# Start-up of the first chunk: projecting in two column halves, with extra transpose banks and the first weight splits moved to GpSimd

A Trainium2 kernel in raw Bass, reviewed for correctness before it was run.

## The reference

~~~python
import jax, jax.numpy as jnp
from jax import lax
import numpy as np
D_MODEL = 1024
BATCH = 1
SEQ = 2048
DEPTH = 1
D_MIX = D_MODEL
D_POOL = D_MIX // 2
POOL_WINDOWS = (2, 4, 8, 16)
N_POOL_GROUPS = len(POOL_WINDOWS)
POOL_GROUP = D_POOL // N_POOL_GROUPS
D_CONV = D_MIX - D_POOL
CONV_WIDTH = 3
D_PROJ = D_POOL + 3 * D_CONV
N_EXPERTS = 16
N_EXPERT_GROUPS = 4
EXPERTS_PER_GROUP = N_EXPERTS // N_EXPERT_GROUPS
TOP_K = 2
D_EXPERT = D_MODEL // 2
EXPERT_BLOCK = 128
ALPHA = float((2 * DEPTH) ** 0.25)
BETA = float((8 * DEPTH) ** -0.25)
LN_EPS = 1e-5
kernel_name = "hybrid_pool_conv_grouped_moe_deepnorm"
def layer_norm(x, g, b):
    xf = x.astype(jnp.float32)
    mu = jnp.mean(xf, axis=-1, keepdims=True)
    xc = xf - mu
    var = jnp.mean(xc * xc, axis=-1, keepdims=True)
    return (xc * lax.rsqrt(var + LN_EPS) * g + b).astype(x.dtype)
def causal_multiscale_pool(v, pool_w, pool_scale):
    bsz, s, _ = v.shape
    vf = v.astype(jnp.float32)
    csum = jnp.cumsum(vf, axis=1)
    n_avail = jnp.arange(1, s + 1, dtype=jnp.float32)
    outs = []
    for g, win in enumerate(POOL_WINDOWS):
        sl = slice(g * POOL_GROUP, (g + 1) * POOL_GROUP)
        cg = csum[..., sl]
        prev = jnp.pad(cg, ((0, 0), (win, 0), (0, 0)))[:, :s]
        mean = (cg - prev) / jnp.minimum(n_avail, float(win))[None, :, None]
        outs.append(mean - vf[..., sl])
    pooled = jnp.stack(outs, axis=2).astype(v.dtype)
    mixed = jnp.einsum("bsgc,gcd->bsgd", pooled, pool_w).reshape(bsz, s, D_POOL)
    return mixed * pool_scale
def gated_short_conv(gate_b, gate_c, u, conv_w, conv_b):
    z = gate_c * u
    y = lax.conv_general_dilated(
        z, conv_w[:, None, :], window_strides=(1,), padding=[(CONV_WIDTH - 1, 0)],
        dimension_numbers=("NWC", "WIO", "NWC"), feature_group_count=D_CONV)
    return gate_b * (y + conv_b)
def hybrid_mixer(h, w_in, pool_w, pool_scale, conv_w, conv_b, w_out):
    proj = h @ w_in
    v = proj[..., :D_POOL]
    gb = proj[..., D_POOL:D_POOL + D_CONV]
    gc = proj[..., D_POOL + D_CONV:D_POOL + 2 * D_CONV]
    u = proj[..., D_POOL + 2 * D_CONV:]
    pool_out = causal_multiscale_pool(v, pool_w, pool_scale)
    conv_out = gated_short_conv(gb, gc, u, conv_w, conv_b)
    return jnp.concatenate([pool_out, conv_out], axis=-1) @ w_out
def grouped_moe(x, w_router, router_bias, w1, w3, w2):
    t, d = x.shape
    probs = jax.nn.softmax((x @ w_router).astype(jnp.float32), axis=-1)
    sel = probs + router_bias.astype(jnp.float32)
    grp_score = lax.top_k(sel.reshape(t, N_EXPERT_GROUPS, EXPERTS_PER_GROUP), 2)[0].sum(-1)
    gidx = jnp.argmax(grp_score, axis=-1)
    gmask = jnp.arange(N_EXPERT_GROUPS)[None, :] == gidx[:, None]
    emask = jnp.repeat(gmask, EXPERTS_PER_GROUP, axis=1)
    _, eidx = lax.top_k(jnp.where(emask, sel, -jnp.inf), TOP_K)
    gate = jnp.take_along_axis(probs, eidx, axis=-1)
    gate = gate / jnp.sum(gate, axis=-1, keepdims=True)
    m = t * TOP_K
    flat_e = eidx.reshape(m).astype(jnp.int32)
    flat_tok = jnp.arange(m, dtype=jnp.int32) // TOP_K
    order = jnp.argsort(flat_e, stable=True)
    e_sorted = flat_e[order]
    counts = jnp.bincount(flat_e, length=N_EXPERTS)
    starts = jnp.cumsum(counts) - counts
    padded = ((counts + EXPERT_BLOCK - 1) // EXPERT_BLOCK) * EXPERT_BLOCK
    pend = jnp.cumsum(padded)
    pstarts = pend - padded
    rank = jnp.arange(m, dtype=jnp.int32) - starts[e_sorted]
    dest_sorted = (pstarts[e_sorted] + rank).astype(jnp.int32)
    dest = jnp.zeros((m,), jnp.int32).at[order].set(dest_sorted)
    n_rows = ((m + EXPERT_BLOCK - 1) // EXPERT_BLOCK + N_EXPERTS) * EXPERT_BLOCK
    n_blocks = n_rows // EXPERT_BLOCK
    xbuf = jnp.zeros((n_rows, d), x.dtype).at[dest].set(x[flat_tok])
    blk_start = jnp.arange(n_blocks, dtype=jnp.int32) * EXPERT_BLOCK
    blk_e = jnp.minimum(jnp.searchsorted(pend, blk_start, side="right"), N_EXPERTS - 1)
    def expert_block(args):
        xb, e = args
        hid = jax.nn.silu(xb @ w1[e]) * (xb @ w3[e])
        return hid @ w2[e]
    ybuf = lax.map(expert_block, (xbuf.reshape(n_blocks, EXPERT_BLOCK, d), blk_e))
    ybuf = ybuf.reshape(n_rows, d)
    y = ybuf[dest].reshape(t, TOP_K, d) * gate[..., None].astype(x.dtype)
    return jnp.sum(y, axis=1)
def setup_inputs(seed: int = 0) -> dict:
    key = jax.random.key(seed)
    ks = jax.random.split(key, 20)
    f32 = jnp.float32
    nrm = lambda k, shape: jax.random.normal(k, shape, f32)
    return {
        "x": nrm(ks[0], (BATCH, SEQ, D_MODEL)),
        "ln_in_g": 1.0 + 0.02 * nrm(ks[1], (D_MODEL,)),
        "ln_in_b": 0.02 * nrm(ks[2], (D_MODEL,)),
        "w_in": nrm(ks[3], (DEPTH, D_MODEL, D_PROJ)) * D_MODEL ** -0.5,
        "pool_w": nrm(ks[4], (DEPTH, N_POOL_GROUPS, POOL_GROUP, POOL_GROUP)) * POOL_GROUP ** -0.5,
        "pool_scale": 1.0 + 0.1 * nrm(ks[5], (DEPTH, D_POOL)),
        "conv_w": nrm(ks[6], (DEPTH, CONV_WIDTH, D_CONV)) * CONV_WIDTH ** -0.5,
        "conv_b": 0.02 * nrm(ks[7], (DEPTH, D_CONV)),
        "w_out": nrm(ks[8], (DEPTH, D_MIX, D_MODEL)) * (D_MIX ** -0.5 * BETA),
        "ln1_g": 1.0 + 0.02 * nrm(ks[9], (DEPTH, D_MODEL)),
        "ln1_b": 0.02 * nrm(ks[10], (DEPTH, D_MODEL)),
        "w_router": nrm(ks[11], (D_MODEL, N_EXPERTS)) * D_MODEL ** -0.5,
        "router_bias": 0.01 * nrm(ks[12], (N_EXPERTS,)),
        "exp_w1": nrm(ks[13], (DEPTH, N_EXPERTS, D_MODEL, D_EXPERT)) * D_MODEL ** -0.5,
        "exp_w3": nrm(ks[14], (DEPTH, N_EXPERTS, D_MODEL, D_EXPERT)) * D_MODEL ** -0.5,
        "exp_w2": nrm(ks[15], (DEPTH, N_EXPERTS, D_EXPERT, D_MODEL)) * (D_EXPERT ** -0.5 * BETA),
        "ln2_g": 1.0 + 0.02 * nrm(ks[16], (DEPTH, D_MODEL)),
        "ln2_b": 0.02 * nrm(ks[17], (DEPTH, D_MODEL)),
    }
def reference(x, ln_in_g, ln_in_b, w_in, pool_w, pool_scale, conv_w, conv_b, w_out,
              ln1_g, ln1_b, w_router, router_bias, exp_w1, exp_w3, exp_w2, ln2_g, ln2_b):
    bsz, s, d = x.shape
    h = layer_norm(x, ln_in_g, ln_in_b)
    for l in range(DEPTH):
        mix = hybrid_mixer(h, w_in[l], pool_w[l], pool_scale[l], conv_w[l], conv_b[l], w_out[l])
        h = layer_norm(ALPHA * h + mix, ln1_g[l], ln1_b[l])
        ffn = grouped_moe(h.reshape(bsz * s, d), w_router, router_bias,
                          exp_w1[l], exp_w3[l], exp_w2[l]).reshape(bsz, s, d)
        h = layer_norm(ALPHA * h + ffn, ln2_g[l], ln2_b[l])
    return h
_drawn_inputs = setup_inputs
def setup_inputs(seed=0):
    import zlib
    import numpy as np
    out = dict(_drawn_inputs(seed))
    spreads = {}
    factors = {}
    for name, (base, spread) in spreads.items():
        noise = np.random.default_rng([zlib.crc32(name.encode()), seed]).standard_normal(out[name].shape)
        drawn = base * np.exp(spread * noise) if base else spread * noise
        out[name] = __import__('jax').numpy.asarray(drawn.astype(out[name].dtype))
    for name, factor in factors.items():
        out[name] = (out[name] * factor).astype(out[name].dtype)
    return out
~~~

## The kernel before

This version passed the check below.

Parts that the change does not touch are left out, as marked.

~~~python
from contextlib import ExitStack
import numpy as np
import concourse.bass as bass
import concourse.mybir as mybir
F32 = mybir.dt.float32
F32R = mybir.dt.float32r
I32 = mybir.dt.int32
U32 = mybir.dt.uint32
ACT = mybir.ActivationFunctionType
ALU = mybir.AluOpType
AX = mybir.AxisListType
P = 128
SEQ = 2048
D = 1024
KT = D // P
CHUNK = 512
NCH = SEQ // CHUNK
TPC = CHUNK // P
NT = SEQ // P
WINDOWS = (2, 4, 8, 16)
NG = len(WINDOWS)
HIST = 16
CONV_W = 3
NE = 16
NEG = 4
EPG = NE // NEG
DE = 512
FT = DE // P
ALPHA = float(2.0 ** 0.25)
EPS = 1e-5
UNIT = 2048
RING = 8
RING1 = 4
CU = 12
EU = 6
MU = NCH * CU
NB = 48
NBP = NB + 1
HOT_T = NT // 2
OOB = 65536.0
BIG = 1.0e30
DVE_PER_CHUNK = 62
ALIGN = 128
# ... lines 44 to 61 left out
def build(nc, x, ln_in_g, ln_in_b, w_in, pool_w, pool_scale, conv_w, conv_b, w_out, ln1_g, ln1_b,
          w_router, router_bias, exp_w1, exp_w3, exp_w2, ln2_g, ln2_b, out):
    h0_dram = nc.dram_tensor("h0_scratch", (SEQ, D), F32).ap()
    h1_dram = nc.dram_tensor("h1_scratch", (SEQ, D), F32).ap()
    sum_dram = nc.dram_tensor("sum_scratch", (SEQ, D), F32).ap()
# ... lines 67 to 72 left out
    with ExitStack() as ctx:
        def sb(name, shape, dt=F32):
            return ctx.enter_context(nc.sbuf_tensor(name, shape, dt))
        def sem(name):
            return ctx.enter_context(nc.semaphore(name))
# ... lines 78 to 94 left out
        ARENA = 15488
# ... lines 96 to 98 left out
        LOW = ARENA - (EU - 2) * UNIT
# ... lines 100 to 139 left out
        NTE = [P, NT, NE]
# ... lines 141 to 199 left out
        fstats = e("fstats", [P, 2, 6])
        fmv = e("fmv", [P, NT, 2])
        fve = e("fve", [P, NT])
        frstd = e("frstd", [P, NT])
        stage_x = Place(arena_at + 4 * LOW, arena_at + 4 * ARENA)("stage_x", [P, EU - 2, UNIT])
        def staged(j):
            return stage[:, j:j + 1, :] if j < 2 else stage_x[:, (j - 1) % 4:(j - 1) % 4 + 1, :]
        e = Place(arena_at + 4 * LOW, arena_at + 4 * ARENA)
        g_2 = e("g_2", [P, D])
        b_2 = e("b_2", [P, D])
        f_rows = Place(ring_hi_end - 4 * RING * UNIT, ring_hi_end)("f_rows", [P, NT, D])
        acc = [ctx.enter_context(nc.psum_tensor(f"acc{i}", [P, 512], F32)) for i in range(4)]
        aux = ctx.enter_context(nc.psum_tensor("aux", [P, 512], F32))
        tp = [ctx.enter_context(nc.psum_tensor(f"tp{i}", [P, 4, P], F32)) for i in range(2)]
        logits = ctx.enter_context(nc.psum_tensor("logits", [P, 512], F32))
        last_banks = [tp, [a[:].rearrange("p (q t) -> p q t", t=P) for a in acc[0:2]]]
        ht_v = [a[:, RING1:RING1 + 2, :].rearrange("p u (k t) -> p (u k) t", t=CHUNK) for a in (ring_hi, ring_lo)]
        mix_v = [a[:, RING1 + 2:RING, :].rearrange("p u (k t) -> p (u k) t", t=CHUNK) for a in (ring_hi, ring_lo)]
        s_gin = sem("ln_in_loaded")
        s_const = sem("const_loaded")
        s_cset = sem("const_set")
        s_pw = sem("pool_w_split")
        s_stage = [sem(f"stage{j}_in") for j in range(EU)]
        s_hi = sem("unit_hi")
        s_lo = sem("unit_lo")
        s_used = sem("unit_used")
        s_ehi = [sem(f"{n}_hi") for n in ("w1", "w3", "w2")]
        s_elo = [sem(f"{n}_lo") for n in ("w1", "w3", "w2")]
        s_x0 = [sem(f"x_first{t}") for t in range(TPC)]
        s_x = [sem("x_in0"), sem("x_in1")]
        s_h = sem("h_rows")
# ... lines 231 to 301 left out
        N_CONST = 7
        @block.sync
        def _(sp):
# ... lines 305 to 315 left out
            def x_first(t):
                sp.dma_start(hres[:, t, :], x_rows[t * P:(t + 1) * P, :]).then_inc(s_x0[t], 16)
            x_first(0)
            sp.dma_start(g_in[:], bc(ln_in_g)).then_inc(s_gin, 16)
            sp.dma_start(b_in[:], bc(ln_in_b)).then_inc(s_gin, 16)
            x_first(1)
            for j in range(CU):
                if j >= 2:
                    sp.wait_ge(s_lo, j - 1)
                load_mixer(j)
                if j < 2:
                    x_first(j + 2)
            with sp.Fori(1, NCH) as c:
                for j in range(CU):
                    sp.wait_ge(s_lo, c * CU + j - 1)
                    load_mixer(j)
            def load_expert(ex, j):
# ... lines 333 to 337 left out
            for j in range(EU):
                if j < 2:
                    sp.wait_ge(s_lo, MU - 1 + j)
                elif j == 2:
                    sp.wait_ge(s_mix, 2 * NCH * NG)
# ... lines 343 to 354 left out
            sp.wait_ge(s_allput, 1)
            for t in range(NT):
                sp.dma_start(f_rows[:, t, :], sum_dram[t * P:(t + 1) * P, :]).then_inc(s_fh[t], 16)
            for t in range(NT):
                sp.wait_ge(s_fo, t + 1)
                sp.dma_start(out_rows[t * P:(t + 1) * P, :], f_rows[:, t, :]).then_inc(s_store, 16)
            sp.wait_ge(s_store, 16 * NT)
        @block.tensor
        def _(pe):
            def three(dst, w_hi, w_lo, x_hi, x_lo, start, stop):
                nc.tensor.matmul(dst, w_hi, x_hi, start=start, stop=False)
                nc.tensor.matmul(dst, w_hi, x_lo, start=False, stop=False)
                return nc.tensor.matmul(dst, w_lo, x_hi, start=False, stop=stop)
            def unit_cols(slot, lo, n):
                return [a[:, slot, lo:lo + n] for a in (ring_hi, ring_lo)]
            def section(slot, which, bank):
                for k in range(KT):
                    w = unit_cols(slot, (2 * k + which) * P, P)
                    mm = three(acc[bank][:], *w, ht_v[0][:, k, :], ht_v[1][:, k, :], k == 0, k == KT - 1)
                return mm
            def transpose_tile(rows, sem_out):
                for b in range(2):
                    for q in range(4):
                        k = 4 * b + q
                        mm = nc.tensor.transpose(tp[b][:, q, :], rows[:, k * P:(k + 1) * P], ident[:])
                    mm.then_inc(sem_out, 1)
            def tr_tile(c, t):
                pe.wait_ge(s_h, c * TPC + t + 1)
                if not (isinstance(c, int) and c == 0 and t == 0):
                    pe.wait_ge(s_trlo, (c * TPC + t) * 2)
                if t == 0 and not (isinstance(c, int) and c <= 1):
                    pe.wait_ge(s_h1tc, (c - 1) * TPC * 2)
                transpose_tile(hres[:, t, :] if isinstance(c, int) and c == 0 else hrow[:, t % 2, :], s_tr)
            def pool_map(c, g):
                if isinstance(c, int) and c == 0 and g == 0:
                    pe.wait_ge(s_pw, 2)
                    pe.wait_ge(s_const, 16 * N_CONST)
                pe.wait_ge(s_polo, c * NG + g + 1)
                if not (isinstance(c, int) and c == 0 and g == 0):
                    pe.wait_ge(s_mix, (c * NG + g) * 2)
                three(aux[:], pw_hi[:, g, :], pw_lo[:, g, :], mix_v[0][:, g, :], mix_v[1][:, g, :], True, True)\
                    .then_inc(s_pm, 1)
            def h1_tile(c, t):
                pe.wait_ge(s_h1, c * TPC + t + 1)
                if t >= 1:
                    pe.wait_ge(s_h1tc, (c * TPC + t) * 2)
                transpose_tile(hres[:, t, :], s_h1t)
            def route_tile(c, t):
                pe.wait_ge(s_h1tc, (c * TPC + t + 1) * 2)
                tile = (c * TPC + t)
                dst = logits[:, bass.ds(tile * NE, NE)]
                for k in range(KT):
                    mm = nc.tensor.matmul(dst, h1t[:, k, :], wr[:, k, :], start=(k == 0), stop=(k == KT - 1))
                mm.then_inc(s_log, 1)
            LAST = NCH - 1
            def chunk(c, first, last):
                for j in range(8):
                    g = j // 2
                    pe.wait_ge(s_lo, c * CU + j + 1)
                    if j == 0:
                        pe.wait_ge(s_trlo, (c + 1) * TPC * 2)
                    slot = j % RING1
                    for which in range(2):
                        sct = (j % 2) * 2 + which
                        if g == 0 and not first:
                            pe.wait_ge(s_res, c * 2 * TPC - TPC + sct + 1)
                        if g > 0:
                            pe.wait_ge(s_free[sct], c * NG + g)
                        section(slot, which, sct).then_inc(s_sec[sct], 1)
                    if j % 2 == 0 and g > 0:
                        pool_map(c, g - 1)
                    if not first:
                        if 3 <= j < 7:
                            route_tile(c - 1, j - 3)
                        if 2 <= j < 6:
                            h1_tile(c - 1, j - 2)
                def half(j, t, n, b):
# ... lines 432 to 437 left out
                    if b == 1:
                        mm.then_inc(s_out, 1)
                    return mm
                for j in range(8, 10 if last else CU):
# ... lines 442 to 446 left out
                    if j == 9:
                        pe.wait_ge(s_mix, (c * NG + 4) * 2)
                    pe.wait_ge(s_lo, c * CU + j + 1)
                    for t in range(TPC):
                        if j == 8:
                            pe.wait_ge(s_free[t], (c + 1) * NG)
                        if j == 10:
                            pe.wait_ge(s_res, c * 2 * TPC + t + 1)
                        mm = half(j, t, n, b)
                        if j == 8 and t == 1:
                            pool_map(c, 3)
                    if b == 0:
                        mm.then_inc(s_used, 1)
                    if not last and j < CU - 1:
                        tr_tile(c + 1, j - 7)
                if last:
                    pe.wait_ge(s_lo, c * CU + CU)
                    for t in range(TPC):
                        pe.wait_ge(s_res, c * 2 * TPC + t + 1)
                        half(10, t, 1, 0)
                        half(11, t, 1, 1)
            pe.wait_ge(s_cset, 1)
            for t in range(TPC):
                tr_tile(0, t)
            chunk(0, True, False)
            with pe.Fori(1, NCH - 1) as c:
                chunk(c, False, False)
            chunk(LAST, False, True)
            def h1_last(t):
                pe.wait_ge(s_h1, LAST * TPC + t + 1)
                if t < 2:
                    pe.wait_ge(s_res, NCH * 2 * TPC)
                else:
                    pe.wait_ge(s_h1tc, (LAST * TPC + t - 1) * 2)
                for b in range(2):
                    for q in range(4):
                        k = 4 * b + q
                        mm = nc.tensor.transpose(last_banks[t % 2][b][:, q, :], hres[:, t, k * P:(k + 1) * P], ident[:])
                    mm.then_inc(s_h1t, 1)
            def route_last(t):
                pe.wait_ge(s_h1tc, (LAST * TPC + t + 1) * 2)
                tile = LAST * TPC + t
                for k in range(KT):
                    mm = nc.tensor.matmul(logits[:, tile * NE:(tile + 1) * NE], (h1t, h1t_b)[t % 2][:, k, :], wr[:, k, :],
                                          start=(k == 0), stop=(k == KT - 1))
                mm.then_inc(s_log, 1)
            h1_last(0)
            for t in range(TPC):
# ... lines 495 to 500 left out
            nc.tensor.matmul(acc[0][:, 0:256], upper[:], flat, start=True, stop=True)
            nc.tensor.matmul(acc[1][:, 0:256], ones[:], flat, start=True, stop=True).then_inc(s_pre, 1)
            for k in range(2):
                for t in range(NT):
                    if t % HOT_T == 0:
                        pe.wait_ge(s_hot, 2 * k + t // HOT_T + 1)
                    mm = nc.tensor.matmul(acc[2][:, 0:2 * NBP], hot_r[:, k, t, :],
                                          hot_b[:, k, t].rearrange("p v b -> p (v b)"),
                                          start=k == 0 and t == 0, stop=k == 1 and t == NT - 1)
            mm.then_inc(s_lst, 1)
            def x_tile(b):
                pe.wait_ge(s_gat, b * 16 + 16)
                if not (isinstance(b, int) and b == 0):
                    pe.wait_ge(s_xtlo, b * 2)
                transpose_tile(xg[:], s_xt)
            def up(e_of, which, used):
                for h in range(2):
                    pe.wait_ge(s_elo[which], e_of * 2 + h + 1)
                    for q in range(4):
                        k = 4 * h + q
                        xs = unit_cols(2 * which + h, q * 512, 512)
                        mm = three(acc[which][:], xt_hi[:, k, :], xt_lo[:, k, :], *xs,
                                   k == 0, k == KT - 1)
                mm.then_inc(used, 1)
            def down(e_of):
                for h in range(2):
                    pe.wait_ge(s_elo[2], e_of * 2 + h + 1)
                    for q in range(2):
                        k = 2 * h + q
                        for n in range(2):
                            xs = unit_cols(4 + h, q * 1024 + n * 512, 512)
                            mm = three(acc[2 + n][:], ht_hi[:, k, :], ht_lo[:, k, :], *xs,
                                       k == 0, k == FT - 1)
                mm.then_inc(s_w2, 1)
            def hid_tile(b):
                pe.wait_ge(s_hid, b + 1)
                if not (isinstance(b, int) and b == 0):
                    pe.wait_ge(s_htlo, b)
                for q in range(FT):
                    mm = nc.tensor.transpose(aux[:, q * P:(q + 1) * P], hid[:, q * P:(q + 1) * P], ident[:])
                mm.then_inc(s_htr, 1)
            pe.wait_ge(s_tab, 1)
            nb = pe.value_load(nblocks[0:1, 0:1], min_val=NE, max_val=NB)
# ... lines 544 to 567 left out
        def _(act):
            def split_hi(slot_in, landed, slot):
                act.wait_ge(s_stage[slot_in], landed)
                nc.scalar.copy(ring_hi[:, slot:slot + 1, :], staged(slot_in)).then_inc(s_hi, 1)
            def split_hi_expert(ex, j):
                act.wait_ge(s_stage[j], (ex + 1) * 16 + (MU // 2 * 32 if j < 2 else 0))
                nc.scalar.copy(ring_hi[:, j:j + 1, :], staged(j)).then_inc(s_ehi[j // 2], 1)
            def unit_ahead(c, j, last):
                ja = j + RING1 - 1
                if ja >= CU and last:
                    return
                slot_in = ja % 2
                landed = (c * (CU // 2) + (ja // 2) + 1) * 32
                if not (isinstance(c, int) and c == 0 and j == 0):
                    if j == 0:
                        act.wait_ge(s_out, c * 2 * TPC)
                    elif j < 9:
                        q = (j - 1) // 2
                        act.wait_ge(s_sec[3 if (j - 1) % 2 else 1], c * NG + q + 1)
                    elif j == 10:
                        act.wait_ge(s_out, c * 2 * TPC + TPC)
                    else:
                        act.wait_ge(s_used, c * 2 + (1 if j == 9 else 2))
                split_hi(slot_in, landed, ja % RING1)
            def tr_hi(c, t):
                for b in range(2):
                    act.wait_ge(s_tr, (c * TPC + t) * 2 + b + 1)
                    nc.scalar.copy(ht_v[0][:, 4 * b:4 * b + 4, t * P:(t + 1) * P], tp[b][:]).then_inc(s_trhi, 1)
            def pool_mix_hi(c, g):
                act.wait_ge(s_pm, c * NG + g + 1)
                nc.scalar.activation(mix_v[0][:, g, :], aux[:], ACT.Copy, scale=ps[:, g:g + 1]).then_inc(s_pmhi, 1)
            def conv_mix_hi(c, g):
                act.wait_ge(s_cv, c * NG + g + 1)
                nc.scalar.copy(mix_v[0][:, NG + g, :], cacc[:]).then_inc(s_cvhi, 1)
            def h1t_copy(c, t):
                for b in range(2):
                    act.wait_ge(s_h1t, (c * TPC + t) * 2 + b + 1)
                    nc.scalar.copy(h1t[:, 4 * b:4 * b + 4, :], tp[b][:]).then_inc(s_h1tc, 1)
            def alpha_h1(c, t):
                act.wait_ge(s_h1out[t], c * 16 + 16)
                act.wait_ge(s_h1t, (c * TPC + t + 1) * 2)
                nc.scalar.mul(hres[:, t, :], hres[:, t, :], ALPHA).then_inc(s_ah, 1)
                act.wait_ge(s_ah, c * TPC + t + 1)
                act.dma_start(sum_dram[bass.ds((c * TPC + t) * P, P), :], hres[:, t, :]).then_inc(s_ahout[t], 16)
            def res_load(c, t):
                act.wait_ge(s_ahout[t], c * 16)
                act.wait_ge(s_h0out[t], c * 16)
                act.dma_start(hres[:, t, :], h0_dram[bass.ds((c * TPC + t) * P, P), :]).then_inc(s_hres[t], 16)
            def chunk(c, first, last):
                for j in range(CU):
                    if j == 9:
# ... lines 619 to 627 left out
                    if j < 8 and j % 2 == 0:
                        if g > 0:
                            conv_mix_hi(c, g - 1)
                        if not (first and g == 0):
                            act.wait_ge(s_cv, c * NG + g)
                        act.wait_ge(s_sec[1], c * NG + g + 1)
                        nc.scalar.copy(zext[:, 2:], acc[1][:]).then_inc(s_free[1], 1)
                    if j < 8 and j % 2 == 1:
                        if g > 0:
                            pool_mix_hi(c, g - 1)
                        act.wait_ge(s_z, c * NG + g + 1)
                        if not (first and g == 0):
                            act.wait_ge(s_mix, (c * NG + g) * 2 - 1)
                        nc.scalar.activation(cacc[:], zext[:, 2:], ACT.Identity, scale=cw[:, 2, g:g + 1],
                                             bias=cb[:, g:g + 1]).then_inc(s_zt, 1)
                        act.wait_ge(s_sec[2], c * NG + g + 1)
                        if not (first and g == 0):
                            act.wait_ge(s_pool, c * NG + g)
                        nc.scalar.copy(vext[:, HIST:], acc[2][:]).then_inc(s_free[2], 1)
                        act.wait_ge(s_pool, c * NG + g + 1)
                        nc.scalar.copy(mix_v[0][:, g, :], sum_a[:, HIST:]).then_inc(s_pohi, 1)
                    if j == 8:
                        conv_mix_hi(c, 3)
                        if not last:
                            tr_hi(c + 1, 0)
                    if 9 <= j and not last:
                        tr_hi(c + 1, j - 8)
            for t in range(TPC):
                tr_hi(0, t)
                if t < 2:
                    split_hi(t, 32, t)
            split_hi(0, 64, 2)
            act.wait_ge(s_const, 16 * N_CONST)
            nc.scalar.copy(pw_hi[:], pw_raw).then_inc(s_pw, 1)
            chunk(0, True, False)
            with act.Fori(1, NCH - 1) as c:
                chunk(c, False, False)
            chunk(NCH - 1, False, True)
            act.wait_ge(s_out, NCH * 2 * TPC)
            for t in range(TPC):
                for b in range(2):
                    act.wait_ge(s_h1t, ((NCH - 1) * TPC + t) * 2 + b + 1)
                    if t >= 2:
                        act.wait_ge(s_log, (NCH - 1) * TPC + t - 1)
                    nc.scalar.copy((h1t, h1t_b)[t % 2][:, 4 * b:4 * b + 4, :], last_banks[t % 2][b][:])\
                        .then_inc(s_h1tc, 1)
            split_hi_expert(0, 0)
# ... lines 675 to 684 left out
            def x_hi(b):
                for h in range(2):
                    act.wait_ge(s_xt, b * 2 + h + 1)
                    nc.scalar.copy(xt_hi[:, 4 * h:4 * h + 4, :], tp[h][:]).then_inc(s_xthi, 1)
            def hid_hi(b):
                act.wait_ge(s_htr, b + 1)
                nc.scalar.copy(ht_hi[:], aux[:].rearrange("p (k t) -> p k t", t=P)).then_inc(s_hthi, 1)
            def silu(b):
                act.wait_ge(s_w1, b + 1)
                if not (isinstance(b, int) and b == 0):
                    act.wait_ge(s_hid, b)
                nc.scalar.activation(act_a[:], acc[0][:], ACT.Silu).then_inc(s_silu, 1)
            def y_rows(b):
                act.wait_ge(s_w2, b + 2)
# ... lines 699 to 702 left out
            def units_hi(ex, w):
                for j in (2 * w, 2 * w + 1):
                    split_hi_expert(ex, j)
            def turn(b, first):
                e_of = act.value_load(table[0:1, 0, bass.ds(b, 1)], min_val=0, max_val=NE - 1)
                ends = act.value_load(table[0:1, 1, bass.ds(b, 1)], min_val=0, max_val=1)
# ... lines 709 to 734 left out
        def _(dve):
            ch = Chain(dve, s_dve)
            V = nc.vector
            def split_lo(slot_in, count, slot):
                dve.wait_ge(s_hi, count)
                hi, lo = (a[:, slot:slot + 1, :] for a in (ring_hi, ring_lo))
                V.tensor_tensor(lo, staged(slot_in), hi.bitcast(F32), ALU.subtract).then_inc(s_lo, 1)
            def unit_ahead(c, j, last):
                ja = j + RING1 - 1
                if ja >= CU and last:
                    return
                split_lo(ja % 2, c * CU + ja + 1, ja % RING1)
            def norm_stats(rows):
                V.bn_stats(stats[:, 0, :], rows[:, 0:512])
                ch.link(V.bn_stats(stats[:, 1, :], rows[:, 512:1024]))
                carry(dve, s_dve_past)
                ch.link(V.bn_aggr(mv[:], stats[:].rearrange("p a b -> p (a b)")))
                V.tensor_scalar(vareps[:], mv[:, 1:2], EPS, None, ALU.add).then_inc(s_ve, 1)
            def norm_rows(n, rows, g, b, done):
                ch.link(V.scalar_tensor_tensor(out=rows, in0=rows, scalar=mv[:, 0:1], in1=g, op0=ALU.subtract, op1=ALU.mult))
                dve.wait_ge(s_rstd, n + 1)
                V.scalar_tensor_tensor(out=rows, in0=rows, scalar=rstd[:], in1=b, op0=ALU.mult, op1=ALU.add).then_inc(done, 1)
            def ln_h(c, t, n):
                if isinstance(c, int) and c == 0:
                    rows = hres[:, t, :]
                    dve.wait_ge(s_x0[t], 16)
                else:
                    rows = hrow[:, t % 2, :]
                    dve.wait_ge(s_x[t % 2], ((c - 1) * 2 + t // 2 + 1) * 16)
                norm_stats(rows)
                if isinstance(c, int) and c == 0 and t == 0:
                    dve.wait_ge(s_gin, 32)
                norm_rows(n, rows, g_in[:], b_in[:], s_h)
            def ln_h1(c, t, n):
                rows = hres[:, t, :]
                dve.wait_ge(s_res, c * 2 * TPC + TPC + t + 1)
                norm_stats(rows)
                norm_rows(n, rows, g_1[:], b_1[:], s_h1)
            def tr_lo(c, t):
                for b in range(2):
                    dve.wait_ge(s_trhi, (c * TPC + t) * 2 + b + 1)
                    cols = (slice(None), slice(4 * b, 4 * b + 4), slice(t * P, (t + 1) * P))
                    V.tensor_tensor(ht_v[1][cols], tp[b][:], ht_v[0][cols].bitcast(F32), ALU.subtract).then_inc(s_trlo, 1)
            def z_rows(c, g):
                dve.wait_ge(s_sec[0], c * NG + g + 1)
                dve.wait_ge(s_free[1], c * NG + g + 1)
                ch.mark(V.tensor_copy(zext[:, 0:2], zhist[:, g, :]))
                V.tensor_tensor(zext[:, 2:], zext[:, 2:], acc[0][:], ALU.mult).then_inc(s_z, 1)
                dve.wait_ge(s_z, c * NG + g + 1)
                V.tensor_copy(zhist[:, g, :], zext[:, CHUNK:]).then_inc(s_free[0], 1)
            def pool_rows(c, g):
                w = WINDOWS[g]
                n = HIST + CHUNK
                dve.wait_ge(s_free[2], c * NG + g + 1)
                if not (isinstance(c, int) and c == 0 and g == 0):
                    dve.wait_ge(s_pohi, c * NG + g)
                ch.link(V.tensor_copy(vext[:, 0:HIST], vhist[:, g, :]))
                src, k = vext, 1
# ... lines 793 to 804 left out
                ch.link(V.tensor_tensor(sum_a[:, HIST:2 * HIST], sum_a[:, HIST:2 * HIST], vext[:, HIST:2 * HIST], ALU.subtract))
                V.tensor_copy(vhist[:, g, :], vext[:, CHUNK:]).then_inc(s_pool, 1)
            def conv_rows(c, g):
                dve.wait_ge(s_zt, c * NG + g + 1)
# ... lines 809 to 812 left out
            def pooled_split(c, g):
                dve.wait_ge(s_pohi, c * NG + g + 1)
                V.tensor_tensor(mix_v[1][:, g, :], sum_a[:, HIST:], mix_v[0][:, g, :].bitcast(F32),
                                ALU.subtract).then_inc(s_polo, 1)
            def gate_rows(c, g):
                dve.wait_ge(s_sec[3], c * NG + g + 1)
                V.tensor_tensor(cacc[:], cacc[:], acc[3][:], ALU.mult).then_inc(s_cv, 1)
            def conv_lo(c, g):
                dve.wait_ge(s_cvhi, c * NG + g + 1)
                V.tensor_tensor(mix_v[1][:, NG + g, :], cacc[:], mix_v[0][:, NG + g, :].bitcast(F32),
                                ALU.subtract).then_inc(s_mix, 1)
            def pool_mix_lo(c, g):
                dve.wait_ge(s_pmhi, c * NG + g + 1)
                V.scalar_tensor_tensor(out=mix_v[1][:, g, :], in0=aux[:], scalar=ps[:, g:g + 1],
                                       in1=mix_v[0][:, g, :].bitcast(F32), op0=ALU.mult,
                                       op1=ALU.subtract).then_inc(s_mix, 1)
            def residual(c, n, t):
                if n == 0:
# ... lines 831 to 836 left out
                V.scalar_tensor_tensor(out=cols, in0=cols, scalar=ALPHA, in1=acc[t][:], op0=ALU.mult,
                                       op1=ALU.add).then_inc(s_res, 1)
            def chunk(c, first, last):
                n = [TPC if first else (c - 1) * 8 + 2 * TPC]
                def nth():
                    n[0] = n[0] + 1
                    return n[0] - 1
                for j in range(CU):
# ... lines 845 to 869 left out
                    if not last:
# ... lines 871 to 878 left out
                        if j == 10:
                            ln_h(c + 1, 3, nth())
                            tr_lo(c + 1, 2)
                        if j == 11:
                            tr_lo(c + 1, 3)
                            for t in range(TPC):
                                residual(c, 1, t)
                    else:
                        if j == 8:
                            conv_lo(c, 3)
                        if j == 11:
                            for t in range(TPC):
                                residual(c, 1, t)
                                ln_h1(c, t, 8 * NCH - TPC + t)
            ln_h(0, 0, 0)
            ln_h(0, 1, 1)
            for t in range(TPC):
                tr_lo(0, t)
                if t < 2:
                    ln_h(0, t + 2, t + 2)
                if t == 0:
                    split_lo(0, 1, 0)
            for j in range(1, RING1 - 1):
                split_lo(j % 2, j + 1, j)
            dve.wait_ge(s_pw, 1)
            V.tensor_tensor(pw_lo[:], pw_raw, pw_hi[:].bitcast(F32), ALU.subtract).then_inc(s_pw, 1)
            dve.wait_ge(s_cset, 2)
            for g, w in enumerate(WINDOWS):
                ins = V.tensor_scalar(edge[:, g, :], edge[:, g, :], float(w), None, ALU.min)
            ch.link(ins)
            ch.link(V.reciprocal(edge[:], edge[:]))
            chunk(0, True, False)
            with dve.Fori(1, NCH - 1) as c:
                ch.enter(c - 1, DVE_PER_CHUNK)
                chunk(c, False, False)
                ch.leave(NCH - 2)
            chunk(NCH - 1, False, True)
            dve.wait_ge(s_log, NT)
            dve.wait_ge(s_rset, 6)
# ... lines 918 to 997 left out
            HOTB, HOTR = [P, NT, NBP], [P, HOT_T, P]
# ... lines 999 to 1027 left out
            def x_lo(b):
                for h in range(2):
                    dve.wait_ge(s_xthi, b * 2 + h + 1)
                    V.tensor_tensor(xt_lo[:, 4 * h:4 * h + 4, :], tp[h][:], xt_hi[:, 4 * h:4 * h + 4, :].bitcast(F32),
                                    ALU.subtract).then_inc(s_xtlo, 1)
            def hid_rows(b):
                dve.wait_ge(s_silu, b + 1)
# ... lines 1035 to 1040 left out
            def hid_lo(b):
                dve.wait_ge(s_hthi, b + 1)
                V.tensor_tensor(ht_lo[:], aux[:].rearrange("p (k t) -> p k t", t=P), ht_hi[:].bitcast(F32),
                                ALU.subtract).then_inc(s_htlo, 1)
            def units_lo(ex, w):
                for h in range(2):
                    j = 2 * w + h
                    dve.wait_ge(s_ehi[w], ex * 2 + h + 1)
                    V.tensor_tensor(ring_lo[:, j:j + 1, :], staged(j), ring_hi[:, j:j + 1, :].bitcast(F32),
                                    ALU.subtract).then_inc(s_elo[w], 1)
            def turn(b, first):
                e_of = dve.value_load(table[0:1, 0, bass.ds(b, 1)], min_val=0, max_val=NE - 1)
                ends = dve.value_load(table[0:1, 1, bass.ds(b, 1)], min_val=0, max_val=1)
# ... lines 1054 to 1079 left out
            for t in range(NT):
                final_stats(t)
                dve.wait_ge(s_fve, t + 1)
                V.scalar_tensor_tensor(out=f_rows[:, t, :], in0=f_rows[:, t, :], scalar=fmv[:, t, 0:1], in1=g_2[:],
                                       op0=ALU.subtract, op1=ALU.mult).then_inc(s_fm, 1)
        @block.gpsimd
        def _(pool):
            G = nc.gpsimd
# ... lines 1088 to 1094 left out
            G.iota(edge[:], pattern=[[0, NG], [1, HIST]], base=1, channel_multiplier=0,
                   allow_small_or_imprecise_dtypes=True).then_inc(s_cset, 1)
            def inv_root(n):
                pool.wait_ge(s_ve, n + 1)
                G.tensor_tensor(rstd[:], vareps[:], half[:], ALU.pow).then_inc(s_rstd, 1)
            def tile_rows(c, t):
                return bass.ds((c * TPC + t) * P, P)
            def h_norm(c, t, n):
                inv_root(n)
                pool.wait_ge(s_h, c * TPC + t + 1)
                carry(pool, s_pool_past)
                pool.dma_start(h0_dram[tile_rows(c, t), :], hrow[:, t % 2, :]).then_inc(s_h0out[t], 16)
            def x_load(c, t):
                if t >= 2:
                    pool.wait_ge(s_tr, (c * TPC + t - 1) * 2)
                    pool.wait_ge(s_h0out[t - 2], c * 16)
                elif not (isinstance(c, int) and c == 1):
                    pool.wait_ge(s_tr, (c * TPC + t - 1) * 2)
                    pool.wait_ge(s_h0out[t + 2], (c - 1) * 16)
                carry(pool, s_pool_past)
                pool.dma_start(hrow[:, t % 2, :], x_rows[tile_rows(c, t), :]).then_inc(s_x[t % 2], 16)
            def h1_norm(c, t, n):
                inv_root(n)
                pool.wait_ge(s_h1, c * TPC + t + 1)
                carry(pool, s_pool_past)
                pool.dma_start(h1_dram[tile_rows(c, t), :], hres[:, t, :]).then_inc(s_h1out[t], 16)
            def chunk(c, first, last):
                n = TPC if first else (c - 1) * 8 + 2 * TPC
                if not last:
                    x_load(c + 1, 0)
                    x_load(c + 1, 1)
                if not first:
                    for t in range(TPC):
                        h1_norm(c - 1, t, n)
                        n = n + 1
                if not last:
                    h_norm(c + 1, 0, n)
                    h_norm(c + 1, 1, n + 1)
                    x_load(c + 1, 2)
                    x_load(c + 1, 3)
                    h_norm(c + 1, 2, n + 2)
                    h_norm(c + 1, 3, n + 3)
            for t in range(TPC):
                inv_root(t)
            with nc.allow_non_contiguous_dma(reason="small vectors by channel"):
                pool.dma_start(cw[:], conv_w[0].rearrange("w (g p) -> p w g", p=P)).then_inc(s_const, 16)
                pool.dma_start(cb[:], conv_b[0].rearrange("(g p) -> p g", p=P)).then_inc(s_const, 16)
                pool.dma_start(ps[:], pool_scale[0].rearrange("(g p) -> p g", p=P)).then_inc(s_const, 16)
            pool.dma_start(pw_raw, pool_w[0].rearrange("g c d -> c g d")).then_inc(s_const, 16)
            pool.dma_start(wr[:], w_router.rearrange("(k p) e -> p k e", p=P)).then_inc(s_const, 16)
            pool.dma_start(g_1[:], bc(ln1_g[0])).then_inc(s_const, 16)
            pool.dma_start(b_1[:], bc(ln1_b[0])).then_inc(s_const, 16)
            chunk(0, True, False)
            with pool.Fori(1, NCH - 1) as c:
                chunk(c, False, False)
            chunk(NCH - 1, False, True)
            for t in range(TPC):
                h1_norm(NCH - 1, t, 8 * NCH - TPC + t)
            pool.wait_ge(s_out, NCH * 2 * TPC)
# ... lines 1154 to 1170 left out
            for j in range(EU):
                pool.wait_ge(s_ehi[j // 2], j % 2 + 1)
                G.tensor_tensor(ring_lo[:, j:j + 1, :], staged(j), ring_hi[:, j:j + 1, :].bitcast(F32),
                                ALU.subtract).then_inc(s_elo[j // 2], 1)
            pool.wait_ge(s_lst, 1)
            G.memset(xg[:], 0.0).then_inc(s_zero, 1)
# ... lines 1177 to 1236 left out
_INS = ["x", "ln_in_g", "ln_in_b", "w_in", "pool_w", "pool_scale", "conv_w", "conv_b", "w_out", "ln1_g", "ln1_b",
        "w_router", "router_bias", "exp_w1", "exp_w3", "exp_w2", "ln2_g", "ln2_b"]
def kernel(**inputs):
# ... lines 1240 to 1243 left out
    for name in _INS:
        a = np.ascontiguousarray(inputs[name])
        arrays[f"in_{name}"] = a
        args.append(nc.dram_tensor(f"in_{name}", a.shape, mybir.dt.from_np(a.dtype), kind="ExternalInput").ap())
    out = nc.dram_tensor("out", (1, SEQ, D), F32, kind="ExternalOutput").ap()
# ... lines 1249 to 1252 left out
~~~

## The change

The change shortens the time before the tensor engine does useful work in chunk 0. The first two weight units are multiplied against tokens 0–255 as soon as tiles 0 and 1 are transposed, and against tokens 256–511 after tiles 2 and 3. Tile 1 is transposed into the idle banks `acc[2:4]`, so it need not wait for tile 0 to leave `tp`. The low-part subtraction for the first three units moves from the vector engine to GpSimd, and the vector engine interleaves `tr_lo` with the layer norms.

~~~diff
--- before.py
+++ after.py
@@ -211,8 +211,9 @@
         acc = [ctx.enter_context(nc.psum_tensor(f"acc{i}", [P, 512], F32)) for i in range(4)]
         aux = ctx.enter_context(nc.psum_tensor("aux", [P, 512], F32))
         tp = [ctx.enter_context(nc.psum_tensor(f"tp{i}", [P, 4, P], F32)) for i in range(2)]
         logits = ctx.enter_context(nc.psum_tensor("logits", [P, 512], F32))
+        first_banks = [tp, [a[:].rearrange("p (q t) -> p q t", t=P) for a in acc[2:4]], tp, tp]
         last_banks = [tp, [a[:].rearrange("p (q t) -> p q t", t=P) for a in acc[0:2]]]
         ht_v = [a[:, RING1:RING1 + 2, :].rearrange("p u (k t) -> p (u k) t", t=CHUNK) for a in (ring_hi, ring_lo)]
         mix_v = [a[:, RING1 + 2:RING, :].rearrange("p u (k t) -> p (u k) t", t=CHUNK) for a in (ring_hi, ring_lo)]
         s_gin = sem("ln_in_loaded")
@@ -366,26 +367,39 @@
                 nc.tensor.matmul(dst, w_hi, x_lo, start=False, stop=False)
                 return nc.tensor.matmul(dst, w_lo, x_hi, start=False, stop=stop)
             def unit_cols(slot, lo, n):
                 return [a[:, slot, lo:lo + n] for a in (ring_hi, ring_lo)]
-            def section(slot, which, bank):
+            def section(slot, which, bank, cols=slice(0, CHUNK)):
                 for k in range(KT):
                     w = unit_cols(slot, (2 * k + which) * P, P)
-                    mm = three(acc[bank][:], *w, ht_v[0][:, k, :], ht_v[1][:, k, :], k == 0, k == KT - 1)
+                    mm = three(acc[bank][:, cols], *w, ht_v[0][:, k, cols], ht_v[1][:, k, cols], k == 0, k == KT - 1)
                 return mm
-            def transpose_tile(rows, sem_out):
+            def first_units():
+                for h in range(2):
+                    pe.wait_ge(s_trlo, 4 * h + 4)
+                    for j in range(2):
+                        pe.wait_ge(s_lo, j + 1)
+                        for which in range(2):
+                            mm = section(j, which, 2 * j + which, slice(h * 2 * P, (h + 1) * 2 * P))
+                            if h == 1:
+                                mm.then_inc(s_sec[2 * j + which], 1)
+                    if h == 0:
+                        tr_tile(0, 2)
+                        tr_tile(0, 3)
+            def transpose_tile(rows, sem_out, banks=tp):
                 for b in range(2):
                     for q in range(4):
                         k = 4 * b + q
-                        mm = nc.tensor.transpose(tp[b][:, q, :], rows[:, k * P:(k + 1) * P], ident[:])
+                        mm = nc.tensor.transpose(banks[b][:, q, :], rows[:, k * P:(k + 1) * P], ident[:])
                     mm.then_inc(sem_out, 1)
             def tr_tile(c, t):
                 pe.wait_ge(s_h, c * TPC + t + 1)
-                if not (isinstance(c, int) and c == 0 and t == 0):
+                if not (isinstance(c, int) and c == 0 and t < 2):
                     pe.wait_ge(s_trlo, (c * TPC + t) * 2)
                 if t == 0 and not (isinstance(c, int) and c <= 1):
                     pe.wait_ge(s_h1tc, (c - 1) * TPC * 2)
-                transpose_tile(hres[:, t, :] if isinstance(c, int) and c == 0 else hrow[:, t % 2, :], s_tr)
+                transpose_tile(hres[:, t, :] if isinstance(c, int) and c == 0 else hrow[:, t % 2, :], s_tr,
+                               first_banks[t] if isinstance(c, int) and c == 0 else tp)
             def pool_map(c, g):
                 if isinstance(c, int) and c == 0 and g == 0:
                     pe.wait_ge(s_pw, 2)
                     pe.wait_ge(s_const, 16 * N_CONST)
@@ -407,9 +421,11 @@
                     mm = nc.tensor.matmul(dst, h1t[:, k, :], wr[:, k, :], start=(k == 0), stop=(k == KT - 1))
                 mm.then_inc(s_log, 1)
             LAST = NCH - 1
             def chunk(c, first, last):
-                for j in range(8):
+                if first:
+                    first_units()
+                for j in range(2 if first else 0, 8):
                     g = j // 2
                     pe.wait_ge(s_lo, c * CU + j + 1)
                     if j == 0:
                         pe.wait_ge(s_trlo, (c + 1) * TPC * 2)
@@ -465,9 +481,9 @@
                         pe.wait_ge(s_res, c * 2 * TPC + t + 1)
                         half(10, t, 1, 0)
                         half(11, t, 1, 1)
             pe.wait_ge(s_cset, 1)
-            for t in range(TPC):
+            for t in range(2):
                 tr_tile(0, t)
             chunk(0, True, False)
             with pe.Fori(1, NCH - 1) as c:
                 chunk(c, False, False)
@@ -591,9 +607,10 @@
                 split_hi(slot_in, landed, ja % RING1)
             def tr_hi(c, t):
                 for b in range(2):
                     act.wait_ge(s_tr, (c * TPC + t) * 2 + b + 1)
-                    nc.scalar.copy(ht_v[0][:, 4 * b:4 * b + 4, t * P:(t + 1) * P], tp[b][:]).then_inc(s_trhi, 1)
+                    bank = first_banks[t] if isinstance(c, int) and c == 0 else tp
+                    nc.scalar.copy(ht_v[0][:, 4 * b:4 * b + 4, t * P:(t + 1) * P], bank[b][:]).then_inc(s_trhi, 1)
             def pool_mix_hi(c, g):
                 act.wait_ge(s_pm, c * NG + g + 1)
                 nc.scalar.activation(mix_v[0][:, g, :], aux[:], ACT.Copy, scale=ps[:, g:g + 1]).then_inc(s_pmhi, 1)
             def conv_mix_hi(c, g):
@@ -651,12 +668,14 @@
                         if not last:
                             tr_hi(c + 1, 0)
                     if 9 <= j and not last:
                         tr_hi(c + 1, j - 8)
-            for t in range(TPC):
-                tr_hi(0, t)
-                if t < 2:
-                    split_hi(t, 32, t)
+            split_hi(0, 32, 0)
+            tr_hi(0, 0)
+            tr_hi(0, 1)
+            split_hi(1, 32, 1)
+            tr_hi(0, 2)
+            tr_hi(0, 3)
             split_hi(0, 64, 2)
             act.wait_ge(s_const, 16 * N_CONST)
             nc.scalar.copy(pw_hi[:], pw_raw).then_inc(s_pw, 1)
             chunk(0, True, False)
@@ -763,8 +782,10 @@
                     dve.wait_ge(s_x[t % 2], ((c - 1) * 2 + t // 2 + 1) * 16)
                 norm_stats(rows)
                 if isinstance(c, int) and c == 0 and t == 0:
                     dve.wait_ge(s_gin, 32)
+                if isinstance(c, int) and c == 0 and t >= 2:
+                    tr_lo(0, t - 1)
                 norm_rows(n, rows, g_in[:], b_in[:], s_h)
             def ln_h1(c, t, n):
                 rows = hres[:, t, :]
                 dve.wait_ge(s_res, c * 2 * TPC + TPC + t + 1)
@@ -773,9 +794,11 @@
             def tr_lo(c, t):
                 for b in range(2):
                     dve.wait_ge(s_trhi, (c * TPC + t) * 2 + b + 1)
                     cols = (slice(None), slice(4 * b, 4 * b + 4), slice(t * P, (t + 1) * P))
-                    V.tensor_tensor(ht_v[1][cols], tp[b][:], ht_v[0][cols].bitcast(F32), ALU.subtract).then_inc(s_trlo, 1)
+                    bank = first_banks[t] if isinstance(c, int) and c == 0 else tp
+                    V.tensor_tensor(ht_v[1][cols], bank[b][:], ht_v[0][cols].bitcast(F32), ALU.subtract)\
+                        .then_inc(s_trlo, 1)
             def z_rows(c, g):
                 dve.wait_ge(s_sec[0], c * NG + g + 1)
                 dve.wait_ge(s_free[1], c * NG + g + 1)
                 ch.mark(V.tensor_copy(zext[:, 0:2], zhist[:, g, :]))
@@ -891,16 +914,12 @@
                                 residual(c, 1, t)
                                 ln_h1(c, t, 8 * NCH - TPC + t)
             ln_h(0, 0, 0)
             ln_h(0, 1, 1)
-            for t in range(TPC):
-                tr_lo(0, t)
-                if t < 2:
-                    ln_h(0, t + 2, t + 2)
-                if t == 0:
-                    split_lo(0, 1, 0)
-            for j in range(1, RING1 - 1):
-                split_lo(j % 2, j + 1, j)
+            tr_lo(0, 0)
+            ln_h(0, 2, 2)
+            ln_h(0, 3, 3)
+            tr_lo(0, 3)
             dve.wait_ge(s_pw, 1)
             V.tensor_tensor(pw_lo[:], pw_raw, pw_hi[:].bitcast(F32), ALU.subtract).then_inc(s_pw, 1)
             dve.wait_ge(s_cset, 2)
             for g, w in enumerate(WINDOWS):
@@ -1133,10 +1152,19 @@
                     x_load(c + 1, 2)
                     x_load(c + 1, 3)
                     h_norm(c + 1, 2, n + 2)
                     h_norm(c + 1, 3, n + 3)
-            for t in range(TPC):
-                inv_root(t)
+            def split_lo(slot_in, count, slot):
+                pool.wait_ge(s_hi, count)
+                G.tensor_tensor(ring_lo[:, slot:slot + 1, :], staged(slot_in), ring_hi[:, slot:slot + 1, :].bitcast(F32),
+                                ALU.subtract).then_inc(s_lo, 1)
+            inv_root(0)
+            inv_root(1)
+            split_lo(0, 1, 0)
+            inv_root(2)
+            split_lo(1, 2, 1)
+            inv_root(3)
+            split_lo(0, 3, 2)
             with nc.allow_non_contiguous_dma(reason="small vectors by channel"):
                 pool.dma_start(cw[:], conv_w[0].rearrange("w (g p) -> p w g", p=P)).then_inc(s_const, 16)
                 pool.dma_start(cb[:], conv_b[0].rearrange("(g p) -> p g", p=P)).then_inc(s_const, 16)
                 pool.dma_start(ps[:], pool_scale[0].rearrange("(g p) -> p g", p=P)).then_inc(s_const, 16)
~~~

## The check

The check is the build for the chip, then a run in the instruction-level simulator with its race detector on. The run must end, and the outputs must be finite and agree with the reference within bounds. The ways it can end:

A. it passes
B. a data race: two accesses to the same memory (SBUF, PSUM or DRAM) that nothing orders, a PSUM bank conflict among them
C. a semaphore race: a wait that different increments can meet, or an increment or clear that is not ordered with a wait and can change what the wait sees
D. deadlock or hang: instructions wait on each other for ever, whether the build finds the cycle, the simulator stops, or the run times out
E. NaN or inf turns up in an output or on the way
F. wrong values: finite, but they differ from the reference by more than the check allows
G. a read of memory that was never written or still holds another tile's data, or an access out of bounds
H. the build refuses the kernel: no space, an operand or instruction that the hardware rules do not allow, or a check of the builder such as low-precision accumulation
I. the chip stops the program with an error

## The review, before the run

**PSUM banks.** Tile 0 uses `tp`, tile 1 uses `acc[2:4]`, and tiles 2 and 3 use `tp`.
- `tr_tile(0, 1)` has no wait on `s_trlo`, but its banks are fresh.
- The vector order is `tr_lo` 0, 1, 2, 3, with 1 and 2 inside `ln_h(0, 2)` and `ln_h(0, 3)`. So `s_trlo` >= 4 means tiles 0 and 1 have been read by both ScalarE and VectorE.
- `first_units` waits for 4 before its sections overwrite `acc[2]` and `acc[3]`. `tr_tile(0, 2)` waits for 4 and `tr_tile(0, 3)` for 6. Safe.

**Two groups in one bank.** The second half's `start` clears written-bits over the whole bank, but not data (the Trainium skill, PSUM page). The first half's group has already finished, so columns 0:256 survive. `logits` already relies on this.

**Counts.**
- `s_sec` gets one increment per bank, at `h == 1` only, matching the old count. Slots 0 and 1 are released only after their last read.
- `s_hi` rises in the order unit 0, 1, 2.
- `s_stage[0]` >= 64 follows `load_mixer(2)`, which waits for `s_lo` >= 1.

**Deadlock.** The longest chain closes:
- `tr_tile(0, 2)` needs `s_h` >= 3 and the first half.
- The first half needs `s_lo` >= 2, from GpSimd after `inv_root(2)`.
- `inv_root(2)` needs `norm_stats` of tile 2, which precedes `tr_lo(0, 1)`.
- `inv_root(3)` needs `norm_stats` of tile 3, which needs `norm_rows` of tile 2. That is already satisfiable.
- `s_const` DMAs come after the third split, whose `s_hi` >= 3 ScalarE gives before it waits on `s_const`.

No cycle.

**Layer-norm scratch.** `mv`, `vareps` and `rstd` keep their order. The inserted `tr_lo` touches none of them.

**Operands.** The GpSimd subtraction has the same shapes and dtypes as the expert-0 split that already passes. It touches only SBUF. Numerics are unchanged.

**`s_lo`, the least trusted place.** It used to be raised by VectorE alone. Now GpSimd raises it for units 0, 1 and 2, and VectorE from unit 3 on. Waiters read it as "units 0..n−1 are split", which needs GpSimd's third increment to precede VectorE's first.

- VectorE's first is `unit_ahead(0, 0)`, that is `split_lo(1, 4, 3)`. It waits only for `s_hi` >= 4.
- ScalarE's fourth split goes to fresh slot 3 and waits only for `s_stage[1]` >= 64. That needs `load_mixer(3)`, so `s_lo` >= 2, not 3.
- PE gives no help: `first_units` waits for `s_lo` 1 and 2 only.
- The one other path is GpSimd's constant DMAs, then ScalarE's `s_const` wait, then `s_pw`, then VectorE. Those DMAs follow `split_lo(0, 3, 2)` in program order, but no wait makes them follow its completion.

The kernel itself treats compute followed by a DMA on the same engine as unordered. `alpha_h1` puts `act.wait_ge(s_ah, ...)` between the multiply and its DMA. The GpSimd subtraction runs 2048 elements, about 4.5 µs by the measured rate on the GPSIMD page, so the gap is not empty.

The increments are therefore #1 and #2 from GpSimd, then #3 (GpSimd) and #4 (VectorE) unordered. SP's `s_lo` >= 3 before `load_mixer(4)` and PE's `s_lo` >= 3 at `j == 2` can be met by {1, 2, 4}. Slot 2 of `ring_lo` could then be unwritten, or `stage[0]` overwritten while GpSimd reads it.

The expert phase shares `s_elo` between the same engines, but there PE's consumption stands in between. Here nothing does. A `dve.wait_ge(s_lo, 3)` before chunk 0 would close it.

In the usual timing #3 lands first, so values and data accesses would probably look right. The semaphore check is the one likely to object. It passes only if program order into the GpSimd DMAs counts as completion order.

Chances: A 0.32, B 0.07, C 0.53, D 0.03, E 0.01, F 0.01, G 0.01, H 0.02, I 0.00.

Forecast: C

## The result

The version failed with a semaphore race.

~~~text
SemaphoreRace: DVE (I-4137) increments semaphore 111:unit_lo from 3 to 4 and is not ordered after SP (I-157)'s wait for it >= 3, which can be met by Pool (I-5723) (incremented it to 3) and also by this update: on hardware the wait may pass after either.
~~~

## The repair

A later version passed the same check. Against the failing version:

~~~diff
--- before.py
+++ after.py
@@ -376,21 +376,22 @@
             def first_units():
                 for h in range(2):
                     pe.wait_ge(s_trlo, 4 * h + 4)
                     for j in range(2):
                         pe.wait_ge(s_lo, j + 1)
                         for which in range(2):
                             mm = section(j, which, 2 * j + which, slice(h * 2 * P, (h + 1) * 2 * P))
                             if h == 1:
                                 mm.then_inc(s_sec[2 * j + which], 1)
-                    if h == 0:
-                        tr_tile(0, 2)
-                        tr_tile(0, 3)
+                            elif j == 0 and which == 1:
+                                tr_tile(0, 2)
+                            elif j == 1 and which == 0:
+                                tr_tile(0, 3)
             def transpose_tile(rows, sem_out, banks=tp):
                 for b in range(2):
                     for q in range(4):
                         k = 4 * b + q
                         mm = nc.tensor.transpose(banks[b][:, q, :], rows[:, k * P:(k + 1) * P], ident[:])
                     mm.then_inc(sem_out, 1)
             def tr_tile(c, t):
                 pe.wait_ge(s_h, c * TPC + t + 1)
                 if not (isinstance(c, int) and c == 0 and t < 2):
@@ -777,20 +778,20 @@
                 if isinstance(c, int) and c == 0:
                     rows = hres[:, t, :]
                     dve.wait_ge(s_x0[t], 16)
                 else:
                     rows = hrow[:, t % 2, :]
                     dve.wait_ge(s_x[t % 2], ((c - 1) * 2 + t // 2 + 1) * 16)
                 norm_stats(rows)
                 if isinstance(c, int) and c == 0 and t == 0:
                     dve.wait_ge(s_gin, 32)
-                if isinstance(c, int) and c == 0 and t >= 2:
-                    tr_lo(0, t - 1)
+                if isinstance(c, int) and c == 0 and t == 2:
+                    tr_lo(0, 1)
                 norm_rows(n, rows, g_in[:], b_in[:], s_h)
             def ln_h1(c, t, n):
                 rows = hres[:, t, :]
                 dve.wait_ge(s_res, c * 2 * TPC + TPC + t + 1)
                 norm_stats(rows)
                 norm_rows(n, rows, g_1[:], b_1[:], s_h1)
             def tr_lo(c, t):
                 for b in range(2):
                     dve.wait_ge(s_trhi, (c * TPC + t) * 2 + b + 1)
@@ -912,19 +913,21 @@
                         if j == 11:
                             for t in range(TPC):
                                 residual(c, 1, t)
                                 ln_h1(c, t, 8 * NCH - TPC + t)
             ln_h(0, 0, 0)
             ln_h(0, 1, 1)
             tr_lo(0, 0)
             ln_h(0, 2, 2)
             ln_h(0, 3, 3)
+            tr_lo(0, 2)
             tr_lo(0, 3)
+            dve.wait_ge(s_lo, 3)
             dve.wait_ge(s_pw, 1)
             V.tensor_tensor(pw_lo[:], pw_raw, pw_hi[:].bitcast(F32), ALU.subtract).then_inc(s_pw, 1)
             dve.wait_ge(s_cset, 2)
             for g, w in enumerate(WINDOWS):
                 ins = V.tensor_scalar(edge[:, g, :], edge[:, g, :], float(w), None, ALU.min)
             ch.link(ins)
             ch.link(V.reciprocal(edge[:], edge[:]))
             chunk(0, True, False)
             with dve.Fori(1, NCH - 1) as c:
~~~

## Which parts matter

Each of these was run through the same check:

- only the part of the repair at lines 385 to 387 (from `if h == 0:`) of the failing version: failed with a semaphore race, as before
- only the part of the repair at lines 786 to 787 (from `if isinstance(c, int) and c == 0 and t >= 2:`) of the failing version: deadlocked ("DeadlockException: Deadlock detected! / simulate(): machine quiescent with 36 timeline(s) still parked — deadlock: /   core 0 I-157: parked on SemWait { wait: SyncWait { sync_type: semaphore, id: 111, ant_name: Some("unit_lo"), wait_mode: sem_ge_imm, wait_value: Some(3), wait_reg: None }, receive_overhead_ns: 0 }")
- only the part of the repair at lines 921 to 922 (from `tr_lo(0, 3)`) of the failing version: failed with a data race ("PsumBankConflict: PSUM bank conflict (core 0): PE WRITE(tp0) and the earlier DVE READ(tp0) both use PSUM bank 5, partitions 0-31, and nothing orders them: the earlier instruction is DVE instruction #31 and engine PE is only synchronized with DVE instructions through #30. Two engines may not access one 2048-byte PSUM bank within the same 32-partition quadrant at the same time, reads included and whether or not their bytes overlap (here partitions 0-127 on DVE and 0-127 on PE): the bank is one single-ported RAM per partition and the hardware does not arbit")
- the repair without its part at lines 385 to 387 (from `if h == 0:`) of the failing version: passed the check
- the repair without its part at lines 786 to 787 (from `if isinstance(c, int) and c == 0 and t >= 2:`) of the failing version: failed with a data race ("PsumBankConflict: PSUM bank conflict (core 0): PE WRITE(tp0) and the earlier DVE READ(tp0) both use PSUM bank 5, partitions 0-31, and nothing orders them: the earlier instruction is DVE instruction #31 and engine PE is only synchronized with DVE instructions through #30. Two engines may not access one 2048-byte PSUM bank within the same 32-partition quadrant at the same time, reads included and whether or not their bytes overlap (here partitions 0-127 on DVE and 0-127 on PE): the bank is one single-ported RAM per partition and the hardware does not arbit")
- the repair without its part at lines 921 to 922 (from `tr_lo(0, 3)`) of the failing version: deadlocked ("DeadlockException: Deadlock detected! / simulate(): machine quiescent with 55 timeline(s) still parked — deadlock: /   core 0 I-157: parked on SemWait { wait: SyncWait { sync_type: semaphore, id: 111, ant_name: Some("unit_lo"), wait_mode: sem_ge_imm, wait_value: Some(3), wait_reg: None }, receive_overhead_ns: 0 }")

## Why

The fault is in who raises `unit_lo` (`s_lo`). Before the change VectorE alone raised it, in unit order. The change gives units 0, 1 and 2 to GpSimd (`split_lo(0, 1, 0)`, `split_lo(1, 2, 1)`, `split_lo(0, 3, 2)`) and leaves unit 3 onward to VectorE through `unit_ahead`. Every waiter still reads the value n as "units 0 to n−1 are split".

The wait in the message is `sp.wait_ge(s_lo, j - 1)` in the first load loop. The value 3 means `j` is 4, and `load_mixer(4)` follows. It is meant to be met by GpSimd's third increment.

VectorE's first increment is `unit_ahead` for `j` = 0 in chunk 0: `ja` is 3, so it calls `split_lo(1, 4, 3)`. That waits only for `s_hi` >= 4. ScalarE's fourth split waits for `s_stage[1]` >= 64, which needs `load_mixer(3)`, hence `s_lo` >= 2. Nothing in that chain asks for the third increment.

VectorE also passes `dve.wait_ge(s_pw, 1)`. That reaches back through ScalarE's `s_const` wait to the GpSimd DMAs, which stand after `split_lo(0, 3, 2)` in program order. Issue order is not completion, and the check did not accept it.

In the simulated run GpSimd did take the semaphore to 3 and VectorE then took it to 4. The message objects that VectorE's increment is not ordered after SP's wait, so that either increment could meet the wait.

The line that removes this is `dve.wait_ge(s_lo, 3)`, placed before chunk 0. VectorE cannot add its increment until all three from GpSimd have landed, so 3 can mean only units 0 to 2. That is a true cure, because it supplies the missing order.

The wait introduces no cycle: what the third split needs from VectorE (tile statistics, `s_h`, `s_trlo` up to 6) stands earlier in VectorE's code.

The other lines are a move and an interleaving.
- Lines 786 to 787 and the added `tr_lo(0, 2)` belong together: they move `tr_lo(0, 2)` from inside `ln_h(0, 3)` to after it.
- With only the removal, VectorE runs `tr_lo` for tiles 0, 1 and 3. It stops at `tr_lo(0, 3)`, waiting for `s_trhi` >= 7 from ScalarE's `tr_hi(0, 3)`. That call waits for PE's `tr_tile(0, 3)`, which waits for `s_trlo` >= 6 where only 4 was given. ScalarE's `split_hi(0, 64, 2)` comes after `tr_hi(0, 3)`, so `s_hi` stays at 2, `s_lo` stays at 2, and SP parks at 3, as reported.
- With only the addition, `tr_lo(0, 2)` runs twice. The first run already brings `s_trlo` to 6, so PE may transpose tile 3 into `tp` while the second run still reads it. That is the reported conflict on `tp0`.
- The PE interleaving at lines 385 to 387 has nothing to do with the fault. Alone it fails as before, and the repair without it passes.

No run tried the wait without the move. By the code the move does not order GpSimd's third split against VectorE, since VectorE's `tr_lo` calls wait on `s_trhi`, and the waits behind that on ScalarE and PE ask `s_lo` for 2 at most. The smallest repair should therefore be the single line `dve.wait_ge(s_lo, 3)` (not run).

## On a chip

If VectorE's increment landed first, SP could refill `stage` slot 0 while GpSimd still reads it, and PE could read an unfinished slot 2 of `ring_lo`. The Trainium skill's GPSIMD Engine Reference says a Pool instruction's completion holds back only what waits on its semaphore, not the next Pool instruction. By the code, seven DMAs, a ScalarE copy and VectorE's own subtractions lie between the issue of the third split and VectorE's increment, so harm would probably be rare; no chip run is shown.

## The review in hindsight

The review named the letter and the place. The deciding step was to ask which engine raises `s_lo` for each unit, and then whether anything puts GpSimd's third increment before VectorE's first: "#1 and #2 from GpSimd, then #3 (GpSimd) and #4 (VectorE) unordered". It named SP's wait for 3 as one that {1, 2, 4} could meet, which is the wait in the message. It also proposed the very line that the repair adds.

It left one point open: "It passes only if program order into the GpSimd DMAs counts as completion order." The run answered that it does not.

The support it chose there was sound but indirect. In `alpha_h1` the multiply and the DMA are on ScalarE, so its wait shows the kernel's custom on another engine. The rule that Pool completion does not hold back the next Pool instruction argues the point directly.

## What to carry to other kernels

When part of a stream of increments on one semaphore moves to another engine, list every increment with its engine and check that each handover is ordered by a wait, not by program order through a later DMA. A counting wait means "the first n are done" only if no later increment can land before all of the first n have. A wait by the second engine for the first engine's last value is one way to order the handover; check that nothing the first engine still needs stands behind that wait. When a call that raises a semaphore is moved, its removal and its addition must go together: here one half alone deadlocked and the other gave a bank conflict.
